# A change to a kernel

A Trainium2 kernel in raw Bass. Each change is traced through the code before it is run; then its result is given, and at the end why.

## The inputs

From the reference program:

~~~python
D_MODEL = 1024
BATCH = 1
SEQ = 2048
DEPTH = 2
N_MIXERS = 2
N_ATTN_LAYERS = (DEPTH + 1) // 2
N_REC_LAYERS = DEPTH // 2
HEAD_DIM = 64
N_HEADS = D_MODEL // HEAD_DIM
N_KV_HEADS = 2
GROUP = N_HEADS // N_KV_HEADS
ATTN_WIDTH = N_HEADS * HEAD_DIM
KV_WIDTH = N_KV_HEADS * HEAD_DIM
ATTN_IN = 2 * ATTN_WIDTH + 2 * KV_WIDTH
WINDOW = 128
ATTN_BLOCK = 128
ROPE_THETA = 500000.0
ROPE_DIM = HEAD_DIM // 4
REC_HEADS = 8
REC_KEY_DIM = 128
REC_VALUE_DIM = D_MODEL // REC_HEADS
FORGET_DIM = REC_HEADS * REC_KEY_DIM
REC_WIDTH = REC_HEADS * REC_VALUE_DIM
REC_IN = 2 * FORGET_DIM + 2 * REC_WIDTH
REC_CHUNK = 32
NORM_EPS = 1e-6
DEPTH_2 = 1
D_MIX = D_MODEL
GLA_HEADS = 4
GLA_DK = 64
GLA_DV = 128
GLA_KW = GLA_HEADS * GLA_DK
GLA_VW = GLA_HEADS * GLA_DV
GLA_GATE_RANK = 16
GLA_TAU = 16.0
GLA_CHUNK = 64
RWKV_HEAD = 64
RWKV_W = D_MIX - GLA_VW
RWKV_HEADS = RWKV_W // RWKV_HEAD
RWKV_DECAY_RANK = 64
RWKV_A_RANK = 64
RWKV_GN_EPS = 64e-5
GLA_IN = sum(GLA_SPLITS)
def setup_inputs(seed=0):
    out = dict(first_inputs(seed))
    for name, value in second_inputs(seed + 1).items():
        if name != "x":
            out[name + "_2"] = value
    return out
def setup_inputs(seed=0):
    import zlib
    import numpy as np
    out = dict(_drawn_inputs(seed))
    spreads = {}
    factors = {'attn_sinks': 5.612,
     'rec_gnorm_w': 3.957,
     'gla_gate_bias_2': 4.971,
     'gla_norm_w_2': 4.459,
     'rwkv_w_up_2': 4.257,
     'rwkv_a0_2': 6.77,
     'rwkv_k_k_2': 4.081,
     'rwkv_k_a_2': 3.382,
     'rwkv_ln_w_2': 4.76,
     'rwkv_ln_b_2': 22.312}
    for name, (base, spread) in spreads.items():
        noise = np.random.default_rng([zlib.crc32(name.encode()), seed]).standard_normal(out[name].shape)
        drawn = base * np.exp(spread * noise) if base else spread * noise
        out[name] = __import__('jax').numpy.asarray(drawn.astype(out[name].dtype))
    for name, factor in factors.items():
        out[name] = (out[name] * factor).astype(out[name].dtype)
    return out
~~~

## The kernel

This version passes the check below. Parts that the changes do not touch are left out, as marked.

~~~python
import itertools
from contextlib import ExitStack
import numpy as np
import concourse.bass as bass
from concourse import mybir
F32 = mybir.dt.float32
F32R = mybir.dt.float32r
I32 = mybir.dt.int32
I8 = mybir.dt.int8
ACT = mybir.ActivationFunctionType
ALU = mybir.AluOpType
AX = mybir.AxisListType
P = 128
# ... lines 14 to 17 left out
G = 512
# ... lines 19 to 34 left out
CH = 64
# ... lines 36 to 50 left out
for _name, (_, _, _n) in VECTORS.items():
# ... lines 52 to 96 left out
def bc(ap, axis, n):
    a = ap.unsqueeze(axis)
    shape = list(a.shape)
    shape[axis] = n
    return a.broadcast_to(shape)
# ... lines 102 to 104 left out
    def did(self, name):
        assert self.names[(self.n - self.base) % len(self.names)] == name, (name, self.names)
        self.n += 1
        return self.sem, self.each
    def by(self, name, unit=0):
        assert unit >= 0, (name, unit)
        return self.sem, self.each * (self.base + unit * len(self.names) + self.names.index(name) + 1)
# ... lines 112 to 120 left out
        before = self.order[i - len(self.aps)] if i >= len(self.aps) else None
# ... lines 122 to 132 left out
    for _ in gen:
# ... lines 134 to 142 left out
def act(e, out, a, f, bias=0.0, scale=1.0, accum=None):
    if accum is None:
        return e.activation(out, a, f, bias=bias, scale=scale)
    return e.activation(out, a, f, bias=bias, scale=scale, accum_out=accum)
# ... lines 147 to 150 left out
class Core:
# ... lines 152 to 155 left out
        self.before, self.freed, self.ready, self.moved, self.last_store, self.banks_free, self.head = [], [], [], [], None, [], None
# ... lines 157 to 176 left out
    def c(self, name, phase="common"):
        o, w = self.at[phase][name]
        return self.tables[phase][:, o:o + w]
# ... lines 180 to 190 left out
    def room_cut(self, words):
        at = self.used
        return self.room(words), self.arena_cut[:, at:at + words]
    def rooms(self, n, words):
        return [self.room(words) for _ in range(n)]
    def steps(self, name, *names, each=1):
        if name not in self.known:
            self.known[name] = Steps(self.ctx.enter_context(self.nc.semaphore(name)), names, each)
        s = self.known[name]
        s.names, s.base = names, s.n
        if s not in self.every:
            self.every.append(s)
        return s
# ... lines 204 to 206 left out
        self.before = [s.end() for s in self.every if s.n and s not in kept]
# ... lines 208 to 214 left out
    def ln(self, out, a, bias=0.0, scale=1.0):
# ... lines 216 to 236 left out
    b, before = banks.take(f"h{half}", tile)
# ... lines 238 to 243 left out
def keep_rows(k, S, banks, nw, tile, half):
    v = k.dve
    v.wait_ge(*S["pe"].by(f"t{half}", tile))
    v.tensor_tensor(k.hT[:, 4 * half:4 * half + 4, tile * P:(tile + 1) * P],
                    banks.at(f"h{half}", tile).rearrange("p (c t) -> p c t", c=4),
                    bc(nw[:, 4 * half:4 * half + 4], 2, P), ALU.mult).then_inc(*S["hT"].did(f"h{half}"))
def attention(k):
# ... lines 251 to 392 left out
    def on_sp():
# ... lines 394 to 403 left out
        row = lambda out, src: sp.dma_start(out, src.unsqueeze(0).broadcast_to([P, src.shape[0]]))
# ... lines 405 to 517 left out
    def on_act():
        def rounded(n):
            if n < NG * PAIRS:
                a.wait_ge(*w_got[n % WN].by("in", n // WN))
                act(a, w_hi[n % WN], raw[n % WN], ACT.Copy).then_inc(*w_a.did("hi"))
        def na(t):
# ... lines 524 to 526 left out
            act(a, h_at(t), x_at(t), ACT.Square, accum=st[:, 4 * (t % 4):4 * (t % 4) + 1]).then_inc(*N["act"].did("sq"))
        def cut(g, c):
# ... lines 529 to 532 left out
            act(a, h_hi[g][:, c, :], k.hT[:, c, cols(g)], ACT.Copy).then_inc(*h_a.did("hi"))
# ... lines 534 to 561 left out
        def prep(t):
            for half in range(2):
# ... lines 564 to 566 left out
                act(a, qT[:, half * 512:(half + 1) * 512], banks.at(f"q{half}", t), ACT.Copy).then_inc(*Qa.did(f"q{half}"))
            kv = banks.at("k", t)[:, 0:2 * P].rearrange("p (g t) -> p g t", g=2)
            a.wait_ge(*Qpe.by("k", t))
            act(a, k_pair[t % 2][:, :, 1, :], kv, ACT.Copy)
            act(a, k_pair[(t + 1) % 2][:, :, 0, :], kv, ACT.Copy).then_inc(*Qa.did("k"))
        def scores(u):
            mx, ng, rs, se, dn, rc = stats(u)
            lo = view(u)[3]
            a.wait_ge(*s_v.by("ng", u))
            for h in range(QUAD):
                e = act(a, prob4(u)[:, h, lo:], prob4(u)[:, h, lo:], ACT.Exp, bias=ng[:, h:h + 1], accum=rs[:, h:h + 1])
# ... lines 578 to 580 left out
        def turn(u):
            for s in range(0 if u >= 4 else 1, 2):
# ... lines 583 to 588 left out
                act(a, probT4(u)[:, s], banks.at(f"t{s}", u).rearrange("p (h q) -> p h q", h=QUAD),
                    ACT.Copy).then_inc(*(t1_a if s else t0_a).did("t"))
        in_turn(na=na, lead=lead, cut=cut, fill=fill, angles=angles, prep=prep, scores=scores, turn=turn)
    def on_pool():
# ... lines 593 to 596 left out
        def rest(n):
            if n < NG * PAIRS:
                pool.wait_ge(*w_a.by("hi", n))
                for c in range(2):
                    ins = pool.tensor_tensor(w_lo[n % WN][:, c, :], raw[n % WN][:, c, :], w_hi[n % WN][:, c, :], ALU.subtract)
# ... lines 602 to 611 left out
    def on_dve():
        def angles():
# ... lines 614 to 619 left out
            v.tensor_tensor(ang.rearrange("p (n f) -> p n f", f=RH), freq.rearrange("p (n f) -> p n f", f=RH),
                            bc(pos[:, 0:NT], 2, RH), ALU.mult).then_inc(*rope_v.did("ang"))
# ... lines 622 to 644 left out
        def na(t):
            s0 = 4 * (t % 4)
            v.wait_ge(*N["act"].by("sq", t))
# ... lines 648 to 653 left out
        def cut(g, c):
            v.wait_ge(*h_a.by("hi", KC * g + c))
            v.tensor_tensor(k.hT_cut[:, c, cols(g)], k.hT[:, c, cols(g)], h_hi[g][:, c, :], ALU.subtract).then_inc(*h_v.did("lo"))
        def kept(m, i):
            g, b = block_of(m)
            if b < of_rows:
# ... lines 660 to 669 left out
                v.tensor_tensor(out, fb.at(name, n).rearrange("p (i n) -> p i n", i=2),
                                bc(b_row[:, b * WB:(b + 1) * WB], 1, 2), ALU.add).then_inc(*r_v.did("ab"[i]))
# ... lines 672 to 694 left out
        def rope(t):
# ... lines 696 to 702 left out
            cb, sb = bc(csv[:, t, :], 1, NKV), bc(snv[:, t, :], 1, NKV)
            cq, sq = bc(bc(csv[:, t, :], 1, 8), 1, 2), bc(bc(snv[:, t, :], 1, 8), 1, 2)
            v.wait_ge(*r_v.by("b", of_rows * (t // 4) + of_rows - 1))
            for i in range(2):
                v.tensor_tensor(qa[i], q2[i], cq, ALU.mult)
                v.tensor_tensor(qa[2 + i], q2[i], sq, ALU.mult)
# ... lines 709 to 712 left out
            v.tensor_tensor(k2[0], ka[0], ka[3], ALU.subtract)
            v.tensor_tensor(k2[1], ka[1], ka[2], ALU.add)
            v.tensor_tensor(q2[0], qa[0], qa[3], ALU.subtract)
# ... lines 716 to 719 left out
            v.tensor_copy(kd.rearrange("p (g r d) -> p g r d", g=2, r=2),
                          bc(kv_of(t)[:, 0:P].rearrange("p (g d) -> p g d", g=2), 2, 2)).then_inc(*Qv.did("dup"))
        def divide(u):
            mx, ng, rs, se, dn, rc = stats(u)
            lo = view(u)[3]
            v.wait_ge(*s_a.by("sink", u))
            v.tensor_tensor(dn, rs, se, ALU.add).then_inc(*d_v.did("sum"))
# ... lines 727 to 748 left out
        def scores(u):
            mx, ng, rs, se, dn, rc = stats(u)
# ... lines 751 to 767 left out
            v.tensor_tensor(se, sinks[:, h0:h0 + QUAD], mx, ALU.subtract).then_inc(*s_v.did("se"))
# ... lines 769 to 783 left out
def finish_layer(k, x_in, x_out, w_out, bias, post_w, next_w, last_w, h_out=None, head=None):
# ... lines 785 to 788 left out
    pairs, pairs_cut = (x.rearrange("p (c s n) -> p c s n", c=KC, s=2) for x in k.room_cut(2 * KC * D))
# ... lines 790 to 793 left out
    x_at, y_at, junk, st = k.rooms(2, D), k.rooms(2, D), k.room(D), k.room(16)
# ... lines 795 to 839 left out
    def on_sp():
# ... lines 841 to 869 left out
        for name, at, src in rows:
            sp.dma_start(at, src.unsqueeze(0).broadcast_to([P, D])).then_inc(*r_got.did("in"))
# ... lines 872 to 903 left out
    def on_act():
        def cut(t):
            act(a, part(k.hT_cut, t), part(k.oT, t), ACT.Copy).then_inc(*c_a.did("hi"))
        def rest(t):
            s0, y, x = 8 * (t % 2), y_at[t % 2], x_at[t % 2]
            if y_a is not None:
                for n in range(2):
# ... lines 911 to 913 left out
                    act(a, y[:, n * 512:(n + 1) * 512], banks.at(f"m{n}", t), ACT.Copy).then_inc(*y_a.did(f"y{n}"))
# ... lines 915 to 921 left out
        def rounded(c):
            a.wait_ge(*w_got[c].by("in"))
            act(a, wo_hi[:, c, :], wo[:, c, :], ACT.Copy).then_inc(*w_a.did("hi"))
# ... lines 925 to 936 left out
    def on_pool():
        def cut(t):
            pool.wait_ge(*c_a.by("hi", t))
            pool.tensor_tensor(part(k.oT_cut, t), part(k.oT, t), part(k.hT_cut, t), ALU.subtract).then_inc(*c_p.did("lo"))
# ... lines 941 to 952 left out
    def on_dve():
        def mean(t, which):
            s0 = 8 * (t % 2) + 4 * which
            v.wait_ge(*s_a.by(f"sq{which}", t))
# ... lines 957 to 988 left out
        v.tensor_tensor(part(k.oT_cut, 0), part(k.oT, 0), part(k.hT_cut, 0), ALU.subtract).then_inc(*c_v.did("lo"))
        for n, c in enumerate(early + later):
# ... lines 991 to 993 left out
            v.tensor_tensor(wo_lo[:, c, :], wo[:, c, :], wo_hi[:, c, :], ALU.subtract).then_inc(*w_v.did("lo"))
# ... lines 995 to 1011 left out
class RecurrenceHead:
# ... lines 1013 to 1015 left out
        self.got = {i: k.loads(f"wr{i}_loaded") for i, _ in self.order}
        self.rounded = {i: k.steps(f"wr{i}_rounded", "hi") for i, _ in self.order}
        self.rest = {i: k.steps(f"wr{i}_rest", "lo") for i, _ in self.order}
# ... lines 1019 to 1023 left out
        self.lo = {i: column(k.oT_cut, 2 * n) for n, (i, _) in enumerate(self.order)}
        self.hi = {i: column(k.oT_cut, 2 * n + 1) for n, (i, _) in enumerate(self.order)}
# ... lines 1026 to 1032 left out
    def on_act(self, t):
        a = self.k.act
        if t in (7, 8):
            i = self.order[t - 7][0]
            a.wait_ge(*self.got[i].by("in"))
            act(a, self.hi[i], self.raw[i], ACT.Copy).then_inc(*self.rounded[i].did("hi"))
# ... lines 1039 to 1041 left out
        if t in (12, 13):
            for c in range(4 * (t - 12), 4 * (t - 11)):
                act(a, self.h_hi[:, c, :], self.h[:, c, :], ACT.Copy).then_inc(*self.h_a.did("hi"))
    def on_pool(self, t):
        pool = self.k.pool
        if 8 <= t < 12:
# ... lines 1048 to 1050 left out
            for quarter in (2 * (t % 2), 2 * (t % 2) + 1):
                c = slice(2 * quarter, 2 * quarter + 2)
                ins = pool.tensor_tensor(self.lo[i][:, c, :], self.raw[i][:, c, :], self.hi[i][:, c, :], ALU.subtract)
            if t % 2:
                ins.then_inc(*self.rest[i].did("lo"))
    def on_dve(self, t):
        v = self.k.dve
        for c in {12: (0, 1), 13: (2, 3, 4), 14: (5, 6, 7)}.get(t, ()):
            v.wait_ge(*self.h_a.by("hi", c))
            v.tensor_tensor(self.h_lo[:, c, :], self.h[:, c, :], self.h_hi[:, c, :], ALU.subtract).then_inc(*self.h_v.did("lo"))
# ... lines 1061 to 1073 left out
def recurrence(k):
    freed, head, banks_free = k.freed, k.head, k.banks_free
    early = [i for i, _ in head.order]
    k.phase(head.kept)
    nc, pe, a, v, pool, sp = k.nc, k.pe, k.act, k.dve, k.pool, k.sp
    w_in = k.ins["rec_w_in"][0]
    heads = D // RK
    w_at = [k.room_cut(2 * KC * RK) for _ in range(4)]
    raw = [x[0].rearrange("p (s c n) -> p s c n", s=2, c=KC)[:, 0] for x in w_at]
# ... lines 1083 to 1089 stand in the diff
    k.tables["recurrence"] = k.room(w)
    width = LEVELS * G // 2
    sel, sel_at = k.room(width // 4).bitcast(I8), k.oT[:, 0:4, G:G + width // 4]
    kept = k.room(heads * RK)
    lb = k.room(8 * KC)
    l0, l1, lm, bb, ab, nb = (lb[:, i * KC:(i + 1) * KC] for i in range(6))
    gn = k.room(1)
    fb, kb = Banks(k.bank[0:4]), Banks(k.bank[4:8])
# ... lines 1098 to 1100 left out
    hi_of = lambda g: (k.oT_cut if g < NG // 2 else k.hT_cut)[:, :, ((g + NG // 2) % NG) * G:((g + NG // 2) % NG + 1) * G]
    cols = lambda g: slice(g * G, (g + 1) * G)
    view = lambda ap, H: ap.rearrange("p (n a i) -> p n a i", a=2, i=H)
    v4 = lambda ap: split_of(ap, 4)
    own = lambda make, at: [at[i] if i in at else make(i) for i in range(4)]
    w_got = own(lambda i: k.loads(f"wr{i}_loaded"), head.got)
    t_got, sel_got = k.loads("table_loaded"), k.loads("select_loaded")
    w_a = own(lambda i: k.steps(f"wr{i}_rounded", "hi"), head.rounded)
# ... lines 1109 to 1115 stand in the diff
    Fa = k.steps("front_scalar", "thf", "lg", "thq", "dx", "thz", "v")
# ... lines 1117 to 1125 stand in the diff
        s, name = at[kind]
        return s.by(name, u)
    def taken_back(kind, u):
        at = {"diag": (Bv, "diag"), "vt": (Ba, "vt"), "kt": (Bv, "kt"), "ds": (Bv, "st3"), "o": (Bv, "on"), "norm": (Ba, "ln")}
        s, name = at[kind] if kind in at else (Bv, kind)
        return s.by(name, u)
    def in_turn(front, back):
        run(front(0))
        for u in range(UN):
            merge((front(u + 1) if u + 1 < UN else None, 33), (back(u), 28))
    pieces = ((1, "f"), (0, "q"), (3, "z"), (2, "v"))
    name_of = dict(pieces)
    def turns(u):
        return unit(u + 1)[1] if u + 1 < UN and unit(u + 1)[0] == 0 else None
# ... lines 1140 to 1145 stand in the diff
                sp.wait_ge(*Fpe.by(name_of[i], 2 * visit - 1))
            h = visits[visit][1]
            sp.dma_start(raw[i], k.columns_of(w_in, i * D + h * RK, RK)).then_inc(*w_got[i].did("in"))
        for done in freed:
            sp.wait_ge(*done)
        for i, _ in pieces:
            if i not in early:
# ... lines 1153 to 1160 left out
    def on_pe():
# ... lines 1162 to 1183 left out
        def back(u):
# ... lines 1185 to 1194 left out
            ins.then_inc(*Bpe.did("diag"))
            yield
            b, before = kb.take("vt", u)
# ... lines 1198 to 1203 left out
            ins.then_inc(*Bpe.did("vt"))
            yield
            for l in range(LEVELS):
# ... lines 1207 to 1210 left out
                e = e0_at if l == 0 else e_of(u, l - 1)
# ... lines 1212 to 1219 left out
                S = P if H == CH else LOW
# ... lines 1221 to 1224 left out
                ins.then_inc(*Bpe.did(f"l{l}"))
# ... lines 1226 to 1229 left out
            b, before = kb.take("kt", u)
            pe.wait_ge(*Bv.by("dk", u))
            if before is not None:
                pe.wait_ge(*taken_back(*before))
            for j in range(4):
                sl = slice(j * P, (j + 1) * P)
                ins = pe.transpose(b[:, sl], d_of(u, 6)[:, sl], k.c("ident"))
            ins.then_inc(*Bpe.did("kt"))
# ... lines 1238 to 1240 left out
            pe.wait_ge(*Bv.by("kt", u))
            pe.wait_ge(*Ba.by("vt", u))
# ... lines 1243 to 1247 left out
            ins.then_inc(*Bpe.did("ds"))
# ... lines 1249 to 1251 left out
            pe.wait_ge(*Bv.by("s6", u))
            if before is not None:
                pe.wait_ge(*taken_back(*before))
            for j in range(4):
                sl = slice(j * P, (j + 1) * P)
                old = old_state(u, j)
                ins = pe.matmul(b[:, sl], vv[:, sl], sc_at[:, sl], start=True, stop=old is None)
                if old is not None:
                    if j:
                        pe.wait_ge(*Bv.by(f"st{j - 1}", u))
                    ins = pe.matmul(b[:, sl], old, qt_at[:, sl], start=False, stop=True)
# ... lines 1263 to 1276 stand in the diff
    places = {}
    def place_states():
        i = 0
        for u in range(UN):
            h, g = unit(u)
            for j in range(4):
                if j == 3 and g == NG // 2 - 1:
# ... lines 1284 to 1294 left out
    def on_act():
        def split(i, visit):
            a.wait_ge(*w_got[i].by("in", visit))
            act(a, w_hi[i], raw[i], ACT.Copy).then_inc(*w_a[i].did("hi"))
        def round_h(g, c, after=None):
            if after is not None:
                a.wait_ge(*Fpe.by("v", after))
            act(a, hi_of(g)[:, c, :], k.hT[:, c, cols(g)], ACT.Copy).then_inc(*h_a.did("hi"))
        def front(u):
            h, g = unit(u)
            visit = u // 2
            for t in range(33):
                if t == 1 and u % 2 == 0 and u:
                    split(3, visit)
                if t == 8:
# ... lines 1310 to 1316 left out
                    k.ln(lg_at, tf_at, bias=ab[:, h:h + 1], scale=bb[:, h:h + 1]).then_inc(*Fa.did("lg"))
# ... lines 1318 to 1326 left out
                if t == 23:
                    a.wait_ge(*Fp.by("d", u))
                    act(a, e0_at, e0_at, ACT.Exp).then_inc(*Fa.did("dx"))
                if t == 24:
                    a.wait_ge(*Fpe.by("z", u))
                    if u:
                        a.wait_ge(*Bpe.by("vt", u - 1))
# ... lines 1334 to 1341 left out
            act(a, th(u, 2), fb.at("v", u), ACT.Copy).then_inc(*Fa.did("v"))
        def level(u, l):
            a.wait_ge(*Bp.by(f"d{l}", u))
            act(a, d_of(u, l - 1), d_of(u, l - 1), ACT.Exp).then_inc(*Ba.did(f"dx{l}"))
        def back(u):
# ... lines 1347 to 1351 left out
            for l in range(LEVELS):
                if l + 2 < LEVELS:
                    level(u, l + 2)
                    yield
                    if l == 0:
                        a.wait_ge(*Bpe.by("vt", u))
                        act(a, v_at[u % 2], kb.at("vt", u), ACT.Copy).then_inc(*Ba.did("vt"))
                elif l + 2 == LEVELS:
                    if u:
                        a.wait_ge(*Bv.by("st3", u - 1))
                    act(a, eb_at, b_at[u % 2], ACT.Exp).then_inc(*Ba.did("eb"))
                    a.wait_ge(*Bp.by("dk", u))
                    act(a, d_of(u, 6), d_of(u, 6), ACT.Exp).then_inc(*Ba.did("dk"))
                    yield
                yield
            for _ in range(9):
# ... lines 1368 to 1384 stand in the diff
        act(a, l1, l1, ACT.Exp).then_inc(*set_a.did("l1"))
        in_turn(front, back)
    def on_pool():
        def split(i, visit, quarter):
            c = slice(2 * quarter, 2 * quarter + 2)
            if quarter == 0:
                pool.wait_ge(*w_a[i].by("hi", visit))
            ins = pool.tensor_tensor(w_lo[i][:, c, :], raw[i][:, c, :], w_hi[i][:, c, :], ALU.subtract)
            if quarter == 3:
                ins.then_inc(*w_p[i].did("lo"))
        def differences(u, l, d):
            H = 1 << l
            b4, d4 = view(b_at[u % 2], H), view(d, H)
            ref = bc(b4[:, :, 0, H - 1], 2, H)
            pool.tensor_tensor(d4[:, :, 0, :], ref, b4[:, :, 0, :], ALU.subtract)
            return pool.tensor_tensor(d4[:, :, 1, :], b4[:, :, 1, :], ref, ALU.subtract)
        def front(u):
            visit = u // 2
            for t in range(33):
# ... lines 1404 to 1413 left out
                if t == 22:
                    pool.wait_ge(*Fv.by("b", u))
                    if u:
                        pool.wait_ge(*Bpe.by("l0", u - 1))
                    differences(u, 0, e0_at).then_inc(*Fp.did("d"))
                yield
        def level(u, l):
            if l == 1 and u:
                pool.wait_ge(*Bv.by("e2_6", u - 1))
            if l == 2 and u:
                pool.wait_ge(*Bpe.by("kt", u - 1))
            if l == 3 and u:
                pool.wait_ge(*Bv.by("on", u - 1))
            if l >= 4:
                pool.wait_ge(*Bv.by(f"e2_{l - 3}", u))
            differences(u, l, d_of(u, l - 1)).then_inc(*Bp.did(f"d{l}"))
        def back(u):
# ... lines 1431 to 1434 left out
            for l in range(LEVELS):
# ... lines 1436 to 1438 left out
                elif l + 2 == LEVELS:
                    b = b_at[u % 2]
                    pool.wait_ge(*Bv.by("e2_4", u))
                    pool.tensor_tensor(v4(d_of(u, 6)), bc(v4(b)[:, :, P - 1], 2, P), v4(b), ALU.subtract).then_inc(*Bp.did("dk"))
# ... lines 1443 to 1446 left out
        for i, _ in pieces:
# ... lines 1448 to 1452 left out
    def on_dve():
        def rest_h(g, c):
            v.wait_ge(*h_a.by("hi", g * KC + c))
            v.tensor_tensor(k.hT_cut[:, c, cols(g)], k.hT[:, c, cols(g)], hi_of(g)[:, c, :],
                            ALU.subtract).then_inc(*h_v.did("lo"))
        def front(u):
            h, g = unit(u)
            q, kk, b, z = q_at[u % 2], k_at[u % 2], b_at[u % 2], z_at[u % 2]
            for t in range(33):
# ... lines 1462 to 1469 left out
                if t == 25:
                    v.wait_ge(*Fa.by("dx", u))
# ... lines 1472 to 1484 left out
        def level(u, l):
            v.wait_ge(*Ba.by(f"dx{l}", u))
            halves(u, l, e_of(u, l - 1), d_of(u, l - 1), Bv, f"e1_{l}", f"e2_{l}")
        def back(u):
# ... lines 1489 to 1492 left out
            v.wait_ge(*Bpe.by("diag", u))
            v.tensor_tensor(v4(sc_at), v4(kb.at("diag", u)), bc(k.c("ident"), 1, 4), ALU.mult).then_inc(*Bv.did("diag"))
            yield
            yield
            for l in range(LEVELS):
# ... lines 1498 to 1501 left out
                elif l + 2 == LEVELS:
                    d = d_of(u, 6)
                    v.wait_ge(*Ba.by("eb", u))
                    v.tensor_tensor(qt_at, q, eb_at, ALU.mult).then_inc(*Bv.did("qt"))
                    v.wait_ge(*Ba.by("dk", u))
                    v.tensor_tensor(d, d, kk, ALU.mult).then_inc(*Bv.did("dk"))
                    yield
                v.wait_ge(*Bpe.by(f"l{l}", u))
# ... lines 1510 to 1514 left out
            v.wait_ge(*Bpe.by("kt", u))
            v.tensor_copy(kt_at, kb.at("kt", u)).then_inc(*Bv.did("kt"))
            for _ in range(4):
                yield
            bs = kb.at("ds", u)
            v.wait_ge(*Bpe.by("ds", u))
            for j in range(4):
                sl, old, new = slice(j * P, (j + 1) * P), old_state(u, j), places[u, j]
                if j:
                    v.wait_ge(*Bv.by(f"st{j - 1}", u))
                if old is None:
# ... lines 1526 to 1532 stand in the diff
            v.wait_ge(*Bv.by("on", u))
            if u == 0:
                v.wait_ge(*Fpe.by("q", 1))
            stt(v, k.oT[:, h, cols(g)], e_of(u, 6), gn, z, ALU.mult, ALU.mult).then_inc(*Bv.did("out"))
            yield
        k.settle(v)
        v.wait_ge(*t_got.by("in"))
        v.wait_ge(*sel_got.by("in"))
        v.tensor_copy(sel.rearrange("p (a n) -> p a n", a=4), sel_at).then_inc(*set_v.did("sel"))
        v.tensor_copy(l0, k.cols("lb0")).then_inc(*set_v.did("lb0"))
        v.tensor_copy(l1, k.cols("lb1")).then_inc(*set_v.did("lb1"))
# ... lines 1544 to 1546 left out
        v.tensor_tensor(lm, l0, l1, ALU.max).then_inc(*set_v.did("max"))
        v.wait_ge(*set_v.by("max"))
        v.tensor_tensor(l0, l0, lm, ALU.subtract).then_inc(*set_v.did("x0"))
        v.tensor_tensor(l1, l1, lm, ALU.subtract).then_inc(*set_v.did("x1"))
        v.wait_ge(*set_a.by("l1"))
        v.tensor_tensor(lm, l0, l1, ALU.add).then_inc(*set_v.did("sum"))
# ... lines 1553 to 1555 left out
        v.tensor_tensor(l1, l1, lm, ALU.mult).then_inc(*set_v.did("share"))
        v.wait_ge(*set_v.by("share"))
        ts(v, bb, l1, -0.5, ALU.mult, 0.5, ALU.add).then_inc(*set_v.did("bb"))
        v.wait_ge(*set_v.by("bb"))
        ts(v, nb, bb, -1.0, ALU.mult).then_inc(*set_v.did("nb"))
        ts(v, ab, l1, 1e-7, ALU.max).then_inc(*set_v.did("least"))
# ... lines 1562 to 1572 left out
def gla(k):
# ... lines 1574 to 1578 left out
    wide = k.room_cut(4 * KC * P)
    w_at = [k.room_cut(2 * KC * P) for _ in range(3)]
# ... lines 1581 to 1592 left out
    q_at, eb_at, v_at = (k.rooms(2, n) for n in (G, G, 2 * G))
    ki_at, ks_at, kt_at, sc_at, s_at = k.room(G), k.room(G), k.room(G), k.rooms(2, G), k.room(8 * P)
    n_at, kept = k.rooms(2, G), k.rooms(2, P)
    s3 = s_at.rearrange("p (i n) -> p i n", n=P)
    v4 = lambda ap: split_of(ap, 4)
    c8 = lambda ap: ap.rearrange("p (n t) -> p n t", t=CH)
# ... lines 1599 to 1621 left out
    Fa = k.steps("gla_front_scalar", "abs", "ex", "lp", "eb", "en", "v0", "es", "v1", "th0", "th1")
    Fv = k.steps("gla_front_vector", "low", "gate", "b", "ki", "ks", "q", "z0", "z1")
    Fp = k.steps("gla_front_pool", "es")
    Bpe = k.steps("gla_back_products", "kt", "s", "d", "o", "n0", "n1")
    Ba = k.steps("gla_back_scalar", "kt", "sq0", "sq1", "ln0", "rs0", "ln1", "rs1")
    Bv = k.steps("gla_back_vector", "s0", "s1", "st0", *(f"st{i}" for i in range(1, 9)), "on0", "out0", "on1", "out1")
# ... lines 1628 to 1633 left out
    def taken_back(kind, u):
        at = {"kt": (Ba, "kt"), "s0": (Bv, "s0"), "s1": (Bv, "s1"), "d0": (Bv, "st8"), "d1": (Bv, "st8"),
              "o0": (Bv, "on0"), "o1": (Bv, "on1"), "n0": (Ba, "ln0"), "n1": (Ba, "ln1")}
# ... lines 1637 to 1686 left out
    def on_pe():
# ... lines 1688 to 1751 left out
        def back(u):
            g, p = units[u]
            yield
            b = back_bank("kt", u)
# ... lines 1756 to 1758 left out
            ins.then_inc(*Bpe.did("kt"))
            b2 = [back_bank(f"s{h}", u) for h in range(2)]
            for j in range(4):
                for h in range(2):
                    for c in range(2):
                        t0 = slice(j * P + c * CH, j * P + (c + 1) * CH)
                        ins = pe.matmul(b2[h][half(c), t0], ki_at[half(h), t0], q_at[u % 2][half(h), t0], start=True, stop=True)
            ins.then_inc(*Bpe.did("s"))
            yield
            b2 = [back_bank(f"d{h}", u) for h in range(2)]
            pe.wait_ge(*Ba.by("kt", u))
# ... lines 1770 to 1776 left out
            ins.then_inc(*Bpe.did("d"))
# ... lines 1778 to 1789 left out
            for i in range(8):
                t0 = slice(i * CH, (i + 1) * CH)
# ... lines 1792 to 1794 left out
            ins.then_inc(*Bpe.did("o"))
            yield
            yield
            for h in range(2):
                b = back_bank(f"n{h}", u)
                pe.wait_ge(*Ba.by(f"sq{h}", u))
                pe.matmul(b, k.c("ones"), n_at[h], start=True, stop=True).then_inc(*Bpe.did(f"n{h}"))
# ... lines 1802 to 1804 left out
    def on_act():
        def split(n):
            if n < BN:
# ... lines 1808 to 1810 left out
                act(a, w_hi[n % 3], raw[n % 3], ACT.Copy).then_inc(*w_a.did("hi"))
# ... lines 1812 to 1818 left out
        def wide_split(u):
# ... lines 1820 to 1824 left out
            act(a, v_hi, v_raw, ACT.Copy).then_inc(*wv_a.did("hi"))
        def round_h(g, c):
            if g in (1, 2):
                a.wait_ge(*Fpe.by("z1" if c == KC - 1 else f"z1_{c}", 2 * g - 1))
            act(a, hi_of(g, c), k.hT[:, c, cols_of(g)], ACT.Copy).then_inc(*h_a.did("hi"))
# ... lines 1830 to 1833 left out
        def low_kept(g):
# ... lines 1835 to 1837 left out
            act(a, low, fb.at("low", g), ACT.Copy).then_inc(*l_a.did("low"))
        def front(u):
            g, p = units[u]
            def gate():
# ... lines 1842 to 1848 left out
                k.ln(t1, t1, bias=1.0).then_inc(*Fa.did("lp"))
            def decays():
# ... lines 1851 to 1853 left out
                act(a, eb_at[u % 2], b_at, ACT.Exp, scale=1.0 / 16).then_inc(*Fa.did("eb"))
# ... lines 1855 to 1862 left out
            for n in range(2):
# ... lines 1864 to 1870 left out
                if u >= 2 and n == 0:
                    a.wait_ge(*Bpe.by("o", u - 2))
                act(a, vvv(u)[:, 2 * n:2 * n + 2, :], fb.at(f"v{n}", u).rearrange("p (u n) -> p u n", u=2),
                    ACT.Copy).then_inc(*Fa.did(f"v{n}"))
# ... lines 1875 to 1892 left out
        def back(u):
            yield
            a.wait_ge(*Bpe.by("kt", u))
            act(a, kt_at, kb.at("kt", u), ACT.Copy).then_inc(*Ba.did("kt"))
            for _ in range(4 + units[u][1]):
                yield
            a.wait_ge(*Bpe.by("o", u))
            for h in range(2):
                if u:
                    a.wait_ge(*Bv.by(f"out{h}", u - 1))
                act(a, n_at[h], kb.at(f"o{h}", u), ACT.Square).then_inc(*Ba.did(f"sq{h}"))
            yield
            yield
            for h in range(2):
                a.wait_ge(*Bpe.by(f"n{h}", u))
                k.ln(n_at[h], kb.at(f"n{h}", u), bias=k.eps_col(EPS), scale=1.0 / P).then_inc(*Ba.did(f"ln{h}"))
                a.wait_ge(*Ba.by(f"ln{h}", u))
                act(a, n_at[h], n_at[h], ACT.Exp, scale=-0.5).then_inc(*Ba.did(f"rs{h}"))
# ... lines 1911 to 1918 left out
    def on_pool():
        def split(n):
            if n < BN:
                pool.wait_ge(*w_a.by("hi", n))
                for c in range(0, KC, 2):
                    ins = pool.tensor_tensor(w_lo[n % 3][:, c:c + 2, :], raw[n % 3][:, c:c + 2, :], w_hi[n % 3][:, c:c + 2, :], ALU.subtract)
# ... lines 1925 to 1932 left out
        def wide_split(u, chunks):
# ... lines 1934 to 1936 left out
            for c in chunks:
                pool.tensor_tensor(v_lo[:, c, :], v_raw[:, c, :], v_hi[:, c, :], ALU.subtract).then_inc(*wv_p.did(f"lo{c}"))
        def front(u):
            yield
            for i in range(16):
                if i == 5:
# ... lines 1943 to 1945 left out
                    pool.tensor_tensor(c8(es), bc(c8(b_at)[:, :, CH - 1], 2, CH), c8(b_at), ALU.subtract).then_inc(*Fp.did("es"))
# ... lines 1947 to 1958 left out
    def on_dve():
# ... lines 1960 to 1962 left out
        def rest_h(g, c):
            v.wait_ge(*h_a.by("hi", g * KC + c))
            v.tensor_tensor(lo_of(g, c), k.hT[:, c, cols_of(g)], hi_of(g, c), ALU.subtract).then_inc(*h_v.did("lo"))
# ... lines 1966 to 1970 left out
        def front(u):
# ... lines 1972 to 1975 left out
            def sums():
                v.wait_ge(*Fa.by("lp", u))
                v.wait_ge(*Fv.by("low", u))
                v.tensor_tensor(t2, t2, t1, ALU.subtract).then_inc(*Fv.did("gate"))
# ... lines 1980 to 1993 left out
            if u:
                v.wait_ge(*Bpe.by("s", u - 1))
# ... lines 1996 to 1999 left out
            if u >= 2:
                v.wait_ge(*Bpe.by("o", u - 2))
# ... lines 2002 to 2014 left out
        def back(u):
# ... lines 2016 to 2018 left out
            v.wait_ge(*Bpe.by("s", u))
            if u:
                v.wait_ge(*Bpe.by("o", u - 1))
            else:
                v.wait_ge(*cleared.by("sc1"))
            for h in range(2):
                v.copy_predicated(out=v4(sc_at[h]), mask=bc(allow, 1, 4), data=v4(kb.at(f"s{h}", u))).then_inc(*Bv.did(f"s{h}"))
            first = kept[p]
            v.wait_ge(*Bv.by("s1", u))
            v.tensor_copy(s3[:, 0, :], first).then_inc(*Bv.did("st0"))
            v.wait_ge(*Bpe.by("d", u))
            for i in range(8):
                v.wait_ge(*Bv.by(f"st{i}", u))
                stt(v, first if i == 7 else s3[:, i + 1, :], s3[:, i, :], eb_at[u % 2][:, i * CH + CH - 1:(i + 1) * CH],
# ... lines 2033 to 2035 left out
            for h in range(2):
                yield
                v.wait_ge(*Ba.by(f"rs{h}", u))
                v.tensor_tensor(n_at[h], kb.at(f"o{h}", u), n_at[h], ALU.mult).then_inc(*Bv.did(f"on{h}"))
                v.wait_ge(*Bv.by(f"on{h}", u))
# ... lines 2041 to 2065 left out
def delta_rule(k, h_saved):
# ... lines 2067 to 2079 left out
    rooms = lambda n, words: [room(words) for _ in range(n)]
    w_at = [k.room_cut(2 * KC * P) for _ in range(3)]
# ... lines 2082 to 2091 left out
    ends, left = rooms(4, 8), room(16)
    kept, ring = rooms(4, CH), rooms(8, CH)
    sh = room(G + 1)
    kf, r_at, gl, av, kat, tz = (room(G) for _ in range(6))
    vf_at = rooms(2, G)
    b_at, sq, kk_at, rk_at, tt, eb, en = (room(G) for _ in range(7))
    ar_at, beta, kappa, bon_at = rooms(2, 2 * G), room(G), room(G), rooms(3, G)
    SW = G // 2
    tm_at, rh_at, m_at, xz_at = rooms(2, 3 * SW), rooms(2, 2 * SW), rooms(2, 4 * SW), rooms(2, 2 * SW)
    t1_at, wu_at = rooms(2, SW), room(2 * SW)
    gt_at, bu_at, rp_at, yi_at = (rooms(2, SW) for _ in range(4))
# ... lines 2103 to 2111 left out
    swapped = lambda ap, c: ap.rearrange("p (j c t) -> p j c t", c=2, t=CH)[:, :, c]
# ... lines 2113 to 2136 left out
    Fa = k.steps("d_front_scalar", "k0", "k1", "k2", "w0", "a0", "gl", "kat", "av", "sq", "r0", "r1", "r2", "ln", "rs",
                 "al", "eb", "en", "end", "v0", "v1", "v2", "z")
# ... lines 2139 to 2147 left out
    Ca = k.steps("d_carry_scalar", "sq", "ln", "rs")
    Cv = k.steps("d_carry_vector", "s0", "s1", "s2", "s3", "y", "mu", "yn", "ylw", "ybn", "out")
    def taken(kind, n):
        at = {"w": (g_v, "w"), "w0": (Fa, "w0"), "a0": (Fa, "a0"), "z": (Fv, "z"), "r": (Fv, "r"), "k": (Fv, "k"), "v": (Fv, "v"),
# ... lines 2152 to 2156 left out
              "c": (Cv, "s3"), "y": (Cv, "y"), "mean": (Cv, "mu"), "var": (Ca, "ln")}
# ... lines 2158 to 2208 left out
    def on_pe():
# ... lines 2210 to 2216 left out
        def block(kind, g, p, steps, mid={}):
# ... lines 2218 to 2232 left out
        def front(i):
            u = i // 2
            g, p = groups[u]
            def gates():
# ... lines 2237 to 2242 left out
                for n in range(4):
                    t0 = slice(n * P, (n + 1) * P)
                    for r, name in enumerate(("w0", "a0")):
                        for m in range(2):
                            ins = mm(b[r][half(m), t0], up[half(r), p * P + m * CH:p * P + (m + 1) * CH], wa[half(r), t0], start=True, stop=True)
                        if n == 3:
                            ins.then_inc(*Fpe.did(name))
            def squares():
                b = bank(cb, "ss", u)
                pe.wait_ge(*Fa.by("sq", u))
                mm(b, k.c("head_ones"), sq, start=True, stop=True).then_inc(*Fpe.did("ss"))
# ... lines 2254 to 2293 left out
        def scores(s):
            u, tok = s // 2, lambda j, c: slice((4 * (s % 2) + 2 * j + c) * CH, (4 * (s % 2) + 2 * j + c + 1) * CH)
# ... lines 2296 to 2368 left out
        def carry(s):
# ... lines 2370 to 2394 left out
            pe.wait_ge(*Ca.by("sq", s))
# ... lines 2396 to 2398 left out
    def on_act():
        def split(n):
            if n < len(blocks):
# ... lines 2402 to 2404 left out
                act(a, w_hi[n % 3], raw[n % 3], ACT.Copy).then_inc(*w_a.did("hi"))
# ... lines 2406 to 2413 left out
        def round_h(g, c):
# ... lines 2415 to 2418 left out
            act(a, hi_of(g, c), k.hT[:, c, cols_of(g)], ACT.Copy).then_inc(*h_a.did("hi"))
# ... lines 2420 to 2423 left out
        def shifted(kind, b, slot, j, steps, tag, before, after):
            if before is not None:
                a.wait_ge(*before)
            act(a, sh[:, 0:1], left[:, slot:slot + 1], ACT.Copy).then_inc(*steps.did(f"{tag}0"))
# ... lines 2428 to 2431 left out
        def front(i):
# ... lines 2433 to 2441 left out
            def roots():
                a.wait_ge(*Fv.by("max", u))
                k.ln(sq, sq).then_inc(*Fa.did("ln"))
                a.wait_ge(*Fa.by("ln", u))
                act(a, sq, sq, ACT.Exp, bias=k.eps_col(NINE_LN2), scale=-0.5).then_inc(*Fa.did("rs"))
            def decays():
# ... lines 2448 to 2451 left out
                act(a, eb, b_at, ACT.Exp).then_inc(*Fa.did("eb"))
# ... lines 2453 to 2455 left out
                a.wait_ge(*Fa.by("eb", u))
                act(a, ends[u % 4], eb.rearrange("p (n t) -> p n t", t=CH)[:, :, CH - 1], ACT.Copy).then_inc(*Fa.did("end"))
            if i % 2 == 0:
# ... lines 2459 to 2472 left out
                act(a, gl, gl, ACT.Copy, bias=-c_ln, scale=-c_ln).then_inc(*Fa.did("gl"))
# ... lines 2474 to 2476 left out
                act(a, av, av, ACT.Copy, bias=0.5, scale=0.5).then_inc(*Fa.did("av"))
                a.wait_ge(*Fv.by("k", u))
                act(a, sq, kf, ACT.Square, scale=col("kk", p)).then_inc(*Fa.did("sq"))
# ... lines 2480 to 2490 left out
        def scores(s):
# ... lines 2492 to 2494 left out
            act(a, rh4(s)[:, :, :, 0:64], sb.at("tr0", s)[:, 0:SW].rearrange("p (j h t) -> p j h t", j=2, h=2), ACT.Copy).then_inc(*Sa.did("a"))
            act(a, tm_at[s % 2][:, 0:SW], sb.at("tr0", s)[:, SW:2 * SW], ACT.Copy).then_inc(*Sa.did("be"))
            act(a, tm_at[s % 2][:, SW:3 * SW], sb.at("tr1", s), ACT.Copy).then_inc(*Sa.did("kv"))
            yield
        def solve(s):
            a.wait_ge(*Vpe.by("lk", s))
            act(a, rh4(s)[:, :, :, 64:128], sb.at("lk", s)[:, 0:SW].rearrange("p (j h t) -> p j h t", j=2, h=2), ACT.Copy).then_inc(*Va.did("lk"))
# ... lines 2502 to 2504 left out
            act(a, wu_at, sb.at("wu", s), ACT.Copy).then_inc(*Va.did("wu"))
# ... lines 2506 to 2510 left out
            for c in range(2):
                act(a, jct(yi_at[s % 2])[:, :, c], sb.at(f"ry{c}", s)[:, P:2 * P].rearrange("p (j t) -> p j t", j=2),
                    ACT.Copy).then_inc(*Va.did(f"yi{c}"))
            yield
        def carry(s):
# ... lines 2516 to 2518 left out
            act(a, sq_at, y_at, ACT.Square).then_inc(*Ca.did("sq"))
            yield
            a.wait_ge(*Cpe.by("var", s))
            k.ln(sq_at, cb.at("var", s)[:, 0:SW], bias=k.eps_col(GN_EPS), scale=1.0 / HD).then_inc(*Ca.did("ln"))
            a.wait_ge(*Ca.by("ln", s))
            act(a, sq_at, sq_at, ACT.Exp, scale=-0.5).then_inc(*Ca.did("rs"))
# ... lines 2525 to 2532 left out
    def on_pool():
# ... lines 2534 to 2547 left out
        def front(i):
            u = i // 2
            g, p = groups[u]
            def before_decay():
# ... lines 2552 to 2554 left out
                pool.tensor_tensor(tt, b_at, gl, ALU.subtract).then_inc(*Fp.did("t"))
# ... lines 2556 to 2573 left out
    def on_dve():
        def rest_h(g, c):
# ... lines 2576 to 2578 left out
            v.tensor_tensor(lo_of(g, c), k.hT[:, c, cols_of(g)], hi_of(g, c), ALU.subtract).then_inc(*h_v.did("lo"))
# ... lines 2580 to 2590 left out
        def front(i):
# ... lines 2592 to 2604 left out
            def most():
                v.wait_ge(*Fpe.by("ss", u))
                ts(v, sq, cb.at("ss", u), 1e-24, ALU.max, 2.0 ** 18, ALU.mult).then_inc(*Fv.did("max"))
            def unit_keys():
                v.wait_ge(*Fa.by("rs", u))
                v.wait_ge(*Fv.by("r", u))
                stt(v, kk_at, kf, col("kk", p), sq, ALU.mult, ALU.mult).then_inc(*Fv.did("kk"))
                stt(v, rk_at, r_at, col("rk", p), kat, ALU.mult, ALU.mult).then_inc(*Fv.did("rkp"))
            def reads():
# ... lines 2614 to 2617 left out
                v.wait_ge(*Fa.by("eb", u))
                for c in range(2):
                    v.tensor_tensor(swapped(ar[1], 1 - c), swapped(r_at, c), swapped(eb, c), ALU.mult).then_inc(*Fv.did(f"rho{c}"))
# ... lines 2621 to 2623 left out
                v.tensor_tensor(beta, beta, en, ALU.mult).then_inc(*Fv.did("be"))
# ... lines 2625 to 2631 left out
            if i % 2 == 0:
# ... lines 2633 to 2639 left out
                if u:
                    v.wait_ge(*Fa.by("sq", u - 1))
# ... lines 2642 to 2653 left out
        def halve(l, s, ring, steps, t1, vec):
# ... lines 2655 to 2657 left out
            v.tensor_tensor(t1.rearrange("p (n t) -> p n t", t=CH), four("a"), bc(cst(f"low{l}"), 1, 4), ALU.mult).then_inc(*vec.did(f"t{l}"))
# ... lines 2659 to 2664 left out
        def scores(s):
# ... lines 2666 to 2674 left out
            for h in range(2):
                v.tensor_tensor(xz5(s)[:, :, h], sb.at(f"x{h}", s)[:, 0:SW].rearrange("p (m j t) -> p m j t", m=2, j=2),
                                bc(cst("low_up").rearrange("p (m t) -> p m t", m=2), 2, 2), ALU.mult).then_inc(*Sv.did(f"xz{h}"))
            xzf = xz_at[s % 2].rearrange("p (n t) -> p n t", t=CH)
            v.wait_ge(*Sv.by("xz1", s))
            v.tensor_tensor(xzf, xzf, bc(cst("eye64"), 1, 8), ALU.add).then_inc(*Sv.did("xd"))
# ... lines 2681 to 2684 left out
        def solve(s):
# ... lines 2686 to 2691 left out
            for c in range(2):
                b = sb.at(f"gu{c}", s)[:, 0:SW].rearrange("p (j m t) -> p j m t", j=2, m=2)
                v.tensor_tensor(gt4(s)[:, c], b[:, :, 0, :], bc(cst("eye64"), 1, 2), ALU.add).then_inc(*Vv.did(f"g{c}"))
# ... lines 2695 to 2703 left out
        def carry(s):
# ... lines 2705 to 2718 left out
            v.wait_ge(*Ca.by("rs", s))
# ... lines 2720 to 2792 left out
~~~

## The check

Each version is built for the chip and then run in the instruction-level simulator with its race detector on. The run must end, and the outputs must be finite and agree with the reference within bounds. A version can fail by a data race, a semaphore race, a deadlock, NaN or inf, wrong values, a read of memory that it has not written, or a refusal by the build. The simulator fills memory that was never written with NaN and refuses most reads of bytes that still belong to an earlier tile.

## Change 1, to the kernel above

~~~diff
--- before.py
+++ after.py
@@ -1083,7 +1083,10 @@
     w_lo, w_hi = ([x[1].rearrange("p (s c n) -> p s c n", s=2, c=KC)[:, s] for x in w_at] for s in range(2))
     q_at, k_at, b_at, z_at, v_at, th_at = (k.rooms(2, G) for _ in range(6))
     tf_at, lg_at = k.room(G), k.room(G)
-    d_at, e_at = k.rooms(3, G), k.rooms(3, G)
+    d_two, e_two = [k.room_cut(G) for _ in range(3)], [k.room_cut(G) for _ in range(3)]
+    d_at, d_cut, e_at, e_cut = ([x[i] for x in two] for two in (d_two, e_two) for i in range(2))
+    ones_64 = k.room_cut(CH)[1]
+    ones_cut = bc(ones_64, 1, 2)
     sc_at, eb_at, qt_at, kt_at, e0_at = (k.room(G) for _ in range(5))
     state = k.rooms(5, RK)
     o, w = k.spans["recurrence"]
@@ -1109,7 +1112,7 @@
     w_p = own(lambda i: k.steps(f"wr{i}_rest", "lo"), head.rest)
     h_a, h_v = head.h_a, head.h_v
     set_v = k.steps("bounds_prepared", "sel", "lb0", "lb1", "gn", "half", "max", "x0", "x1", "sum", "rc", "share", "bb", "nb", "least", "ab")
-    set_a = k.steps("bounds_exp", "l0", "l1")
+    set_a = k.steps("bounds_exp", "ones", "l0", "l1")
     Fpe = head.products
     fb.take("f", 0)
     fb.take("q", 0)
@@ -1117,9 +1120,9 @@
     Fv = k.steps("front_vector", "k", "b", "q", "e1", "e2", "z")
     Fp = k.steps("front_pool", "d")
     Bpe = k.steps("back_products", "diag", "vt", *(f"l{l}" for l in range(LEVELS)), "kt", "ds", "o", "norm")
-    Ba = k.steps("back_scalar", "dx1", "dx2", "vt", *(f"dx{l}" for l in range(3, 7)), "eb", "dk", "sq", "ln", "rs")
+    Ba = k.steps("back_scalar", "dx1", "dx2", "vt", *(f"dx{l}" for l in range(3, 7)), "eb", "dk", "sq", "hi", "ln", "rs")
     Bv = k.steps("back_vector", "e1_1", "e2_1", "diag", *(x for l in range(5) for x in (f"e1_{l + 2}", f"e2_{l + 2}", f"s{l}")),
-                 "qt", "dk", "s5", "s6", "kt", "st0", "st1", "st2", "st3", "on", "out")
+                 "qt", "dk", "s5", "s6", "kt", "st0", "st1", "st2", "st3", "lo", "on", "out")
     Bp = k.steps("back_pool", *(f"d{l}" for l in range(1, 7)), "dk")
     def taken_front(kind, u):
         at = {"q": (Fv, "q"), "z": (Fv, "z"), "f": (Fa, "thf"), "v": (Fa, "v")}
@@ -1140,6 +1143,7 @@
     th = lambda u, i: th_at[(3 * u + i) % 2]
     d_of = lambda u, i: d_at[(8 * u + i) % 3]
     e_of = lambda u, i: e_at[(7 * u + i) % 3]
+    sq_hi, sq_lo = lambda u: d_cut[(8 * u + 7) % 3], lambda u: e_cut[(7 * u + 6) % 3]
     def on_sp():
         def load(i, visit):
             if visit:
@@ -1263,14 +1267,16 @@
                 if j == 1:
                     yield
             ins.then_inc(*Bpe.did("o"))
-            yield
-            yield
+            for _ in range(3):
+                yield
             b, before = kb.take("norm", u)
-            pe.wait_ge(*Ba.by("sq", u))
+            pe.wait_ge(*Bv.by("lo", u))
+            if u == 0:
+                pe.wait_ge(*set_a.by("ones"))
             if before is not None:
                 pe.wait_ge(*taken_back(*before))
-            pe.matmul(b, k.c("ones"), e_of(u, 6), start=True, stop=True).then_inc(*Bpe.did("norm"))
-            yield
+            pe.matmul(b, ones_cut, sq_hi(u), start=True, stop=False)
+            pe.matmul(b, ones_cut, sq_lo(u), start=False, stop=True).then_inc(*Bpe.did("norm"))
             yield
         pe.wait_ge(*banks_free[0])
         in_turn(front, back)
@@ -1368,17 +1374,19 @@
                 yield
             a.wait_ge(*Bpe.by("o", u))
             act(a, e_of(u, 6), kb.at("o", u), ACT.Square).then_inc(*Ba.did("sq"))
-            yield
-            yield
+            a.wait_ge(*Ba.by("sq", u))
+            act(a, sq_hi(u), e_of(u, 6), ACT.Copy).then_inc(*Ba.did("hi"))
+            for _ in range(3):
+                yield
             a.wait_ge(*Bpe.by("norm", u))
             k.ln(d_of(u, 7), kb.at("norm", u), bias=k.eps_col(4 * EPS), scale=1.0 / P).then_inc(*Ba.did("ln"))
             a.wait_ge(*Ba.by("ln", u))
             act(a, d_of(u, 7), d_of(u, 7), ACT.Exp, scale=-0.5).then_inc(*Ba.did("rs"))
-            yield
         for i, _ in pieces:
             if i not in early:
                 split(i, 0)
         k.settle(a)
+        act(a, ones_64, k.c("ones")[:, 0:CH], ACT.Copy).then_inc(*set_a.did("ones"))
         a.wait_ge(*set_v.by("x0"))
         act(a, l0, l0, ACT.Exp).then_inc(*set_a.did("l0"))
         a.wait_ge(*set_v.by("x1"))
@@ -1526,7 +1534,11 @@
                     v.tensor_copy(new, bs[:, sl]).then_inc(*Bv.did(f"st{j}"))
                 else:
                     stt(v, new, old, eb_at[:, j * P + P - 1:j * P + P], bs[:, sl], ALU.mult, ALU.add).then_inc(*Bv.did(f"st{j}"))
-            for _ in range(7):
+            for _ in range(5):
+                yield
+            v.wait_ge(*Ba.by("hi", u))
+            v.tensor_tensor(sq_lo(u), e_of(u, 6), d_of(u, 7), ALU.subtract).then_inc(*Bv.did("lo"))
+            for _ in range(2):
                 yield
             v.wait_ge(*Ba.by("rs", u))
             v.tensor_tensor(e_of(u, 6), kb.at("o", u), d_of(u, 7), ALU.mult).then_inc(*Bv.did("on"))
~~~

### Trace

1. The hunks in order.
- Rooms: `d_at`/`e_at` become pairs from `room_cut(G)`, and a 64-word `ones_64` and its broadcast `ones_cut` are added.
- Semaphores: `set_a` gains "ones", `Ba` gains "hi", and `Bv` gains "lo".
- Names: `sq_hi`, `sq_lo`.
- PE: three yields, a wait on `Bv` "lo" (and "ones" at u = 0), two accumulating matmuls into the "norm" bank, and one yield fewer after.
- ACT: a wait on "sq", a copy "hi", three yields, a last yield removed, and the set-up copy "ones".
- DVE: seven yields split 5 + 2, with the subtract "lo" between.

2. Unpacking. `([x[i] for x in two] for two in (d_two, e_two) for i in range(2))` yields d[0], d[1], e[0], e[1], which matches `d_at, d_cut, e_at, e_cut`. `room_cut` returns `self.room(words), self.arena_cut[:, at:at + words]` with `at` taken before the room. Both views therefore cover the same bytes. The two lambdas separated by a comma parse as a tuple of two functions. Net growth is 64 words, 256 bytes per partition. The total cannot be formed, because the tables and the arena size are left out.

3. Slots. `sq_hi(u)` is `d_cut[(8u+7)%3]`, the bytes of `d_of(u,7)`. `sq_lo(u)` is `e_cut[(7u+6)%3]`, the bytes of `e_of(u,6)`. At u = 0 these are d slot 1 and e slot 0. At u = 1 they are d slot 0 and e slot 1. At u = 5 they are d slot 47%3 = 2 and e slot 41%3 = 2. The lambdas agree with `d_of`/`e_of` for every u.

4. Does "hi" overwrite a d slot too early? It now writes where "ln" and "rs" wrote before. The earlier user of index 8u+7 is 8u+4, `d_of(u,4)`, level 5. Its last readers are the DVE halves, ending in `e2_5`. ACT first waits `Bpe.by("o", u)`, and PE waited `Bv.by("s6", u)` before it. "s6" comes after `e2_5` in `Bv`. `d_of(u,6)`, read by the "kt" transposes, is index 8u+6, another slot. This closes.

5. Who rewrites that d slot next? Index 8u+10 is `d_of(u+1,2)`, level 3 on Pool, behind `if l == 3 and u: pool.wait_ge(*Bv.by("on", u - 1))`. "on"(u) follows "rs", "ln" and "norm", so the matmul reads are over. For e, index 7u+9 is `e_of(u+1,2)`, level 3 on DVE, written after "on" and "out" of u. The norm reads precede "rs", on which "on" waits.

6. The new chain in one unit. ACT writes `e_of(u,6)` (sq) and waits for "sq", so the copy reads finished bytes; the Trainium skill warns that a same-engine read after write needs that wait. It then writes `sq_hi` and signals "hi". DVE waits "hi", which covers sq too, and writes `sq_lo` over `e_of(u,6)` element for element. Could the in-place subtract misread? Output and first input coincide exactly, with the same step, and `tensor_tensor` has no 2-port mode in the skill's VectorE page. PE waits "lo", hence also "hi" through DVE. "norm" is signalled on the second matmul, and the skill says matmuls complete in program order. ACT waits "norm" before "ln" rewrites the bytes of `sq_hi`. DVE waits "rs" before "on" rewrites those of `sq_lo`. Every pair is ordered.

7. Counts. `did` asserts the name order. ACT issues sq, hi, ln, rs; `Ba` lists "sq", "hi", "ln", "rs". DVE issues st3, lo, on, out; `Bv` lists the same. `set_a` is "ones", "l0", "l1", and the copy is issued before l0. `by` computes values from names, so shifted positions follow automatically. Each semaphore still has one incrementing engine.

8. The ones. The copy comes after `k.settle(a)`, writes all 64 columns from `k.c("ones")[:, 0:CH]`, and PE waits "ones" at u = 0. Later units follow on the same queue. `bc(ones_64, 1, 2)` is [128, 2, 64] with step 0 on the middle dimension, 128 columns of ones in all. Is that legal as a stationary operand? Dim 0 still gives the partitions, and later dims are element steps. The skill states no rule against a zero step in a read. Fast weight load needs a column step, but the skill excludes FP32 from it. Whether the builder takes a three-dimensional stationary operand of this dtype is not shown by a printed line, so this stays a small open risk.

9. Dtypes. Both moving operands and the ones are written through the cut view, so each producer writes in the dtype the matmul reads, as `hT_cut` is written in the kernel. Mixing cut and plain views in the DVE and ACT reads matches `rest_h`. Values: hi plus the rounded remainder keeps almost all of the square, and 1.0 is exact. `start=True, stop=False` then `start=False, stop=True` covers one 512-column bank with no other group in it between.

10. PSUM. "on" reads `kb.at("o", u)` and "ln" reads the "norm" bank, as before. `taken_back("norm")` remains (Ba, "ln"), and "o" remains (Bv, "on"). Neither bank is released earlier.

11. Yields. PE had 2 + 2 and now has 3 + 1. ACT had 2 + 1 and now has 3 + 0. DVE had 7 and now has 5 + 2. Totals hold, so the 33:28 merge keeps its ratio.

12. Can the shift close a cycle? ACT's tail from the loop is 13 yields, then 9, then sq and hi; DVE's is 13, 4, 5, then lo. If both start with three, sq/hi and lo share segment 25, while "on" sits in 27 and rs in 28. ACT then issues the last front(u+1) work before rs(u), including `act(a, th(u, 2), fb.at("v", u), ACT.Copy)`, which needs PE's "v" products of u+1. Do these need DVE work queued behind "on"(u)? The v bank is returned by (Fa, "v") of the previous unit, an ACT step already past. The weights' remainder comes from Pool. Only h remainders in the first head's units come from DVE, and their placement is left out. "lo" itself needs "hi", which needs "o", whose states are DVE segment 20, before "lo". "norm" needs only "lo", "ones" at u = 0 and older bank releases. No printed line closes a loop.

13. Weighing. The riskiest new access is the early ACT write of `sq_hi`; it is closed by `a.wait_ge(*Bpe.by("o", u))` behind `pe.wait_ge(*Bv.by("s6", u))`. Left over are the broadcast stationary operand, 256 bytes of room and the one-segment shift of rs. None shows a fault on the printed lines, so the forecast is a pass.

Verdict before the run: it passes the check (chance of passing: 77 in 100).

### Result

The version was refused by the build.

~~~text
AssertionError: matmul: the stationary operand (lhsT) lowers to [[23784, 128], [0, 2], [1, 64]], which must be a [K, M] pattern with exactly one free dimension (got 3 dims including the partition dim); slice or rearrange lhsT so its free dims merge (the compiler back end: "RHS AP can only have one free dimension")
  line 1282, in on_pe: in_turn(front, back)
  line 1138, in in_turn: merge((front(u + 1) if u + 1 < UN else None, 33), (back(u), 28))
  line 129, in merge: if next(s[0], "end") == "end":
  line 1278, in back: pe.matmul(b, ones_cut, sq_hi(u), start=True, stop=False)
~~~

## Trying a fix

Step 8 raised the three-dimensional stationary operand but left it open; the build refuses it. In the message's pattern, [23784, 128] is the partition dimension, and [0, 2], [1, 64] are the two free dimensions made by `ones_cut = bc(ones_64, 1, 2)`. A step of 0 cannot merge with a step of 1, so the change's 64-word `ones_64` sets it off. This repair uses 128 contiguous columns in the cut view. A wider room would also do if another 64 words fit, but the arena's size is left out. `kt_at` costs none: PE finishes its "ds" reads before "o", and DVE next fills it at "kt" of the following unit, after "rs". ACT can therefore copy the ones there after "o". The other printed stationary operands do not repeat this broadcast.

~~~diff
--- before.py
+++ after.py
@@ -1086,7 +1086,7 @@
     d_two, e_two = [k.room_cut(G) for _ in range(3)], [k.room_cut(G) for _ in range(3)]
     d_at, d_cut, e_at, e_cut = ([x[i] for x in two] for two in (d_two, e_two) for i in range(2))
-    ones_64 = k.room_cut(CH)[1]
-    ones_cut = bc(ones_64, 1, 2)
-    sc_at, eb_at, qt_at, kt_at, e0_at = (k.room(G) for _ in range(5))
+    sc_at, eb_at, qt_at, e0_at = (k.room(G) for _ in range(4))
+    kt_at, kt_cut = k.room_cut(G)
+    ones_cut = kt_cut[:, 0:P]
     state = k.rooms(5, RK)
     o, w = k.spans["recurrence"]
@@ -1113,5 +1113,5 @@
     h_a, h_v = head.h_a, head.h_v
     set_v = k.steps("bounds_prepared", "sel", "lb0", "lb1", "gn", "half", "max", "x0", "x1", "sum", "rc", "share", "bb", "nb", "least", "ab")
-    set_a = k.steps("bounds_exp", "ones", "l0", "l1")
+    set_a = k.steps("bounds_exp", "l0", "l1")
     Fpe = head.products
     fb.take("f", 0)
@@ -1272,6 +1272,4 @@
             b, before = kb.take("norm", u)
             pe.wait_ge(*Bv.by("lo", u))
-            if u == 0:
-                pe.wait_ge(*set_a.by("ones"))
             if before is not None:
                 pe.wait_ge(*taken_back(*before))
@@ -1374,4 +1372,5 @@
                 yield
             a.wait_ge(*Bpe.by("o", u))
+            act(a, ones_cut, k.c("ones"), ACT.Copy)
             act(a, e_of(u, 6), kb.at("o", u), ACT.Square).then_inc(*Ba.did("sq"))
             a.wait_ge(*Ba.by("sq", u))
@@ -1387,5 +1386,4 @@
                 split(i, 0)
         k.settle(a)
-        act(a, ones_64, k.c("ones")[:, 0:CH], ACT.Copy).then_inc(*set_a.did("ones"))
         a.wait_ge(*set_v.by("x0"))
         act(a, l0, l0, ACT.Exp).then_inc(*set_a.did("l0"))
~~~

The stationary operand becomes one run of 128 columns. The ones copy precedes "sq" on ACT, so "hi" and then "lo" cover it before PE reads. The `set_a` name, its increment and its wait leave together, and 64 words of room are returned. The new risk is a left-out use of `kt_at` after "ds", or a later fault the build had not reached, such as the shifted yields; both look modest. Chance of passing: 80 in 100.

The patched version read memory that it had not written, or went out of bounds.

~~~text
RuntimeError: Attempt to read data for sbuf tensor arena (id: 13) accessed memory that's potentially conflicting with
  - arena_cut_51 (line 175, 
~~~

### A second try, on top of the first

The build now accepts the stationary operand, so the first fault is gone and one that it hid shows. The message says that a read through `arena` meets bytes that conflict with `arena_cut_51`. Its line 175 is left out, likely where the cut view is made, and the rest of the message is cut off. ACT writes "hi" through `sq_hi(u)`, a cut view, but the DVE subtract of "lo" reads those bytes as `d_of(u, 7)`, the plain view. That read is in change 1; `rest_h` instead reads `hi_of` through the cut view that wrote it. Step 9 wrongly equated the two. The subtract must read `sq_hi(u)`. The other printed plain reads of these slots follow plain writes, such as "sq", "ln", "rs" and "on"; `kt_at` is wholly rewritten before "ds".

~~~diff
--- before.py
+++ after.py
@@ -1536,5 +1536,5 @@
                 yield
             v.wait_ge(*Ba.by("hi", u))
-            v.tensor_tensor(sq_lo(u), e_of(u, 6), d_of(u, 7), ALU.subtract).then_inc(*Bv.did("lo"))
+            v.tensor_tensor(sq_lo(u), e_of(u, 6), sq_hi(u), ALU.subtract).then_inc(*Bv.did("lo"))
             for _ in range(2):
                 yield
~~~

Both names are the same bytes, so the value, the waits and the counts stay as they were; only the view changes, and it now matches its writer. Later plain uses first overwrite the whole slot, as the loads into `raw` do over `w_lo`. What remains is the chance of a conflict in the part of the message not shown, or of a later fault in the shifted yields. A pass is likely. Chance of passing: 86 in 100.

The patched version passed the check.

The last run confirms both repairs together for the check; the patched version was not run on a chip. The patch cures the build's refusal. Its last line changes only the view: same bytes, same waits. That line satisfies the simulator's rule on views and orders nothing new. It gives up the single set-up copy: ACT now copies 128 columns of ones in each unit. That PE reads `kt_at` at "ds" rests on left-out lines.

## Why change 1 failed

The build's rule, given in the message, decides the first fault: lhsT must have exactly one free dimension. The two free dimensions here would merge only where the outer step equals the inner count times the inner step. The replaced `k.c("ones")`, a plain slice with one free dimension, protected the old line.

The second rule comes from the runs: the simulator refused a plain-view read of bytes last written through the cut view, and accepted it through `sq_hi(u)`. Before the change, the slots of `d_at` had no cut view.

On a chip. The build refuses this version, so no program exists and nothing reaches a chip.

The trace in hindsight. Step 8 went wrong. It derived the right shape, [128, 2, 64] with step 0 in the middle, and asked "Is that legal as a stationary operand?". It then answered with the rule that partitions come from dim 0, which bounds no count of free dimensions, and left "a small open risk". Step 13 carried that into a pass. The merge test was not made, though the printed `bc` gives both steps.

Step 9 is wrong too. It says that the mixed reads match `rest_h`, but `rest_h` reads the rounded part through `hi_of`, a cut view, and the subtract read it as `d_of(u, 7)`, the plain view. The first try's run was refused, and the patched version, which changes only that read, passed. Step 6 ordered the accesses rightly but did not ask through which view each byte is read. The yield counts of step 11 recount correctly.

To carry over. When a change replaces a matmul's stationary operand by a broadcast or reshaped view, write out its [step, count] pairs and check that the free dimensions merge into exactly one; here an outer step of 0 over an inner run of 64 did not. Where one buffer has two tensor names, as `arena` and `arena_cut` here, also check that each read goes through the name that last wrote the bytes.
